# A change to a kernel

A Trainium2 kernel in raw Bass. Each change is traced through the code before it is run; then its result is given, and at the end why.

## The inputs

From the reference program:

~~~python
D_MODEL = 1024
BATCH = 1
SEQ = 128
DEPTH = 2
DEC_BATCH = 1
DEC_SEQ = 512
PAST_LEN = 128
GRID_W = 64
HEAD_DIM = 64
MLA_HEADS = 6
MLA_Q_LORA = 256
MLA_KV_LORA = 128
MLA_NOPE = 64
MLA_ROPE = 32
MLA_V = 64
NA_HEADS = 4
NA_WIN_ROWS = 8
NA_WIN_COLS = 16
GQA_HEADS = 6
GQA_KV_HEADS = 2
MIX_W = MLA_HEADS * MLA_V + NA_HEADS * HEAD_DIM + GQA_HEADS * HEAD_DIM
D_FF = -(-8 * D_MODEL // (3 * 256)) * 256
ROPE_THETA = 10000.0
Q_BLOCK = 128
EPS = 1e-6
NEG_INF = -1e30
OFF_CKV = MLA_Q_LORA
OFF_KROPE = OFF_CKV + MLA_KV_LORA
OFF_NA = OFF_KROPE + MLA_ROPE
OFF_GQA = OFF_NA + 3 * NA_HEADS * HEAD_DIM
OFF_GK = OFF_GQA + GQA_HEADS * HEAD_DIM
OFF_GV = OFF_GK + GQA_KV_HEADS * HEAD_DIM
IN_COLS = OFF_GV + GQA_KV_HEADS * HEAD_DIM
kernel_name = 'hybrid_mla_natten_gqa_diffusion_step'
~~~

The reference program's inputs, by name, type and shape:

~~~text
x_prompt: float32 [1, 128, 1024]
x_sample: float32 [1, 512, 1024]
cache_mla_ckv: float32 [1, 2, 128, 128]
cache_mla_krope: float32 [1, 2, 128, 32]
cache_na_k: float32 [1, 2, 128, 4, 64]
cache_na_v: float32 [1, 2, 128, 4, 64]
cache_gqa_k: float32 [1, 2, 128, 2, 64]
cache_gqa_v: float32 [1, 2, 128, 2, 64]
c: float32 [1, 1024]
c_ctx: float32 [1024]
w_ada: float32 [2, 1024, 6144]
b_ada: float32 [2, 6144]
norm_mix_g: float32 [2, 1024]
norm_ffn_g: float32 [2, 1024]
w_in: float32 [2, 1024, 1824]
mla_q_norm_g: float32 [2, 256]
mla_kv_norm_g: float32 [2, 128]
w_q_up: float32 [2, 256, 576]
w_kv_up: float32 [2, 128, 768]
na_rpb: float32 [2, 4, 15, 31]
gqa_q_norm_g: float32 [2, 64]
gqa_k_norm_g: float32 [2, 64]
w_out: float32 [2, 1024, 1024]
w_gate: float32 [2, 1024, 2816]
w_up: float32 [2, 1024, 2816]
w_down: float32 [2, 2816, 1024]
final_norm_g: float32 [1024]
~~~

## The kernel

This version passes the check below. Parts that the changes do not touch are left out, as marked.

~~~python
from contextlib import ExitStack
import concourse.bass as bass
from concourse import mybir
F32 = mybir.dt.float32
F32R = mybir.dt.float32r
ALU = mybir.AluOpType
ACT = mybir.ActivationFunctionType
AX = mybir.AxisListType
P = 128
DM = 1024
KD = DM // P
LAT, CTX, T = 512, 128, 640
HALF = T // 2
# ... lines 14 to 27 left out
FB = 2816 // 256
# ... lines 29 to 38 left out
SEVEN = {1: 0}
QB = FB - 1
A11, S3, S2, S1, A22, A12, S4 = range(7)
PRODUCTS = [(0, A11, "B11", True), (1, S2, "t2", True), (2, S3, "T3", True), (3, S1, "t1", True),
            (0, A12, "B21", False), (2, A22, "T4", False), (3, S4, "B22", False)]
# ... lines 44 to 50 stand in the diff
MLA_SCALE = 96.0 ** -0.5
HD_SCALE = 0.125
HEADS = [("na", h) for h in range(4)] + [("mla", h) for h in range(6)] + [("gqa", h) for h in range(6)]
PAIR_TILE = [3, 4, 0, 1, 2, 5, 6, 7]
NH = len(HEADS)
NP = NH // 2
# ... lines 57 to 169 left out
def build(nc, a, out):
    ctx = ExitStack()
    with ctx:
        def sem(name):
            return ctx.enter_context(nc.semaphore(name))
        def sb(name, shape, dt=F32, scope=ctx):
            return scope.enter_context(nc.sbuf_tensor(name, shape, dt))
        x = sb("x", [P, KD, T])
        s0 = ExitStack()
# ... lines 179 to 192 stand in the diff
        rstd = sb("rstd", [P, T])
        rms5 = sb("rms5", [P, NT])
# ... lines 195 to 235 left out
        act2 = sb("act2", [P, 2, 2, T], F32R, s13)
        wlo = sb("wlo", [P, 14, 512], F32R, s13)
        whi = sb("whi", [P, 14, 512], F32R, s13)
        dlo = sb("dlo", [P, 2, DM], F32R, s13)
        dhi = sb("dhi", [P, 2, DM], F32R, s13)
# ... lines 241 to 245 left out
        wraw = sb("wraw", [P, 14, 512], F32, s14)
        sb("pad_whi", [P, 14, 512], F32, s14)
        draw = sb("draw", [P, 2, DM], F32, s14)
# ... lines 249 to 291 left out
        Q = sb("Q", [P, 2, 2, T], F32R)
# ... lines 293 to 295 left out
        V = sb("V", [P, 2, 2, 6, 192], F32R)
# ... lines 297 to 301 left out
        ps = ctx.enter_context(nc.psum_tensor("ps", [P, 8, 512], F32))
# ... lines 303 to 383 left out
        y_ps = sem("y_ps")
        x_done = sem("x_done")
# ... lines 386 to 392 left out
        gu_ps = sem("gu_ps")
        sl_ready = sem("sl_ready")
        mm_ready = sem("mm_ready")
        act_hi = sem("act_hi")
        act_ready = sem("act_ready")
        first_in = [sem(f"first_in{i}") for i in range(3)]
        first_hi = sem("first_hi")
        first_ready = sem("first_ready")
        quarter_in = [sem(f"quarter_in{i}") for i in range(2)]
        sum_in = [sem(f"sum_in{i}") for i in range(2)]
# ... lines 403 to 405 left out
        product_ps = [sem(f"product_ps{i}") for i in range(2)]
        p1_out = [sem(f"p1_out{i}") for i in range(2)]
        joined = [sem(f"joined{i}") for i in range(2)]
# ... lines 409 to 411 left out
        silu_ready = sem("silu_ready")
        m_ready = sem("m_ready")
        piece_hi = sem("piece_hi")
        piece_ready = sem("piece_ready")
        down_in = sem("down_in")
        down_hi = sem("down_hi")
        down_ready = sem("down_ready")
# ... lines 419 to 427 left out
        XD = KD + FB * KD
# ... lines 429 to 478 left out
        def window(eng, l, h):
            v = a["rpb"][l, h, :]
            src = bass.AP(tensor=v.tensor, offset=v.offset, ap=[[15, 16], [1, 8], [1, WIN]])
            eng.dma_start(win[:, 0:WIN], src).then_inc(win_in if h else win_first, 16)
        def norm_unit(po, l, u):
# ... lines 484 to 492 left out
            po.tensor_scalar(t, t, rinv[:, u:u + 1], 1.0, ALU.mult, ALU.mult).then_inc(p_ready, 1)
        def flat(bank):
            return ps[:, bank:bank + 2, :].rearrange("p a b -> p (a b)")
        def h_of(l, nrm, k):
            if nrm and l in SEVEN:
                return h_all[:, k % 4, 2 * (k // 4):2 * (k // 4) + 2, :].rearrange("p a b -> p (a b)")
# ... lines 499 to 508 stand in the diff
        @block.sync
        def _(sp):
            def quarters(l, m, b, after):
                src = a["gate_q" if m == 0 else "up_q"][SEVEN[l], b]
                s = 7 * m
                if after is not None:
                    sp.wait_ge(product_ps[m], after + 3)
                    sp.wait_ge(sum_in[m], 32 * (SEVEN[l] * QB + b - 1))
                sp.dma_start(wraw[:, s + A11:s + S2 + 1], src[0].unsqueeze(1).broadcast_to([P, 3, 512])).then_inc(quarter_in[m], 16)
                if after is not None:
                    sp.wait_ge(product_ps[m], after + 6)
                sp.dma_start(wraw[:, s + S1:s + A22 + 1], src[3].unsqueeze(1).broadcast_to([P, 2, 512])).then_inc(quarter_in[m], 16)
                sp.dma_start(wraw[:, s + A12], src[1]).then_inc(quarter_in[m], 16)
            def down_load(l, b):
                sp.dma_start(draw[:], a["w_down"][l, b * 256:(b + 1) * 256, :].rearrange("(j p) n -> p j n", p=P)).then_inc(down_in, 16)
            def ada_load(l, t):
                dst, arrived, _, _ = ada_slot(l, t)
# ... lines 526 to 529 left out
                sp.dma_start(dst, a["w_adaT"][l, t * P:(t + 1) * P, :]).then_inc(arrived, 16)
# ... lines 531 to 535 left out
            for l in range(DEPTH):
# ... lines 537 to 598 left out
                for o in range(KD):
# ... lines 600 to 607 left out
                            for t in GATE[:2]:
                                ada_load(l, t)
                    if o == 3 and l in SEVEN:
# ... lines 611 to 617 stand in the diff
                        sp.dma_start(gw_raw[:, 0], a["w_gate"][l, :, 0:256].rearrange("(k p) n -> p k n", p=P)).then_inc(gw_in, 16)
                        sp.dma_start(gw_raw[:, 1], a["w_up"][l, :, 0:256].rearrange("(k p) n -> p k n", p=P)).then_inc(gw_in, 16)
                        sp.dma_start(dw_raw[:], a["w_down"][l, 0:256, :].rearrange("(j p) n -> p j n", p=P)).then_inc(dw_in, 16)
# ... lines 621 to 623 left out
                if l + 1 < DEPTH:
                    sp.wait_ge(y_ps, l * XD + KD)
                    for t in AHEAD[0]:
                        ada_load(l + 1, t)
                for b in range(1, FB) if l in SEVEN else ():
                    n = SEVEN[l] * QB + b - 1
                    if b == 1:
                        sp.wait_ge(gu_ps, l * FB * 8 + 8)
# ... lines 632 to 639 stand in the diff
                    sp.dma_start(gw_raw[:, 0], a["w_gate"][l, :, b * 256:(b + 1) * 256].rearrange("(k p) n -> p k n", p=P)).then_inc(gw_in, 16)
                    sp.dma_start(gw_raw[:, 1], a["w_up"][l, :, b * 256:(b + 1) * 256].rearrange("(k p) n -> p k n", p=P)).then_inc(gw_in, 16)
                    sp.wait_ge(dw_ready, l * FB + b)
                    sp.dma_start(dw_raw[:], a["w_down"][l, b * 256:(b + 1) * 256, :].rearrange("(j p) n -> p j n", p=P)).then_inc(dw_in, 16)
# ... lines 644 to 653 left out
        def _(pe):
            def split_mm(dst, lh, ll, rh, rl, start, stop):
                pe.matmul(dst, lh, rh, start=start, stop=False, skip_group_check=True)
                pe.matmul(dst, lh, rl, start=False, stop=False, skip_group_check=True)
                return pe.matmul(dst, ll, rh, start=False, stop=stop, skip_group_check=True)
            def token_sums(n, tile, first, last):
                bank = NORM_BANK[n]
                for t in range(NT):
                    m = pe.matmul(ps[:, bank, 2 * t:2 * t + 2], tile[:, t * P:(t + 1) * P], ones[:, 0:2],
                                  start=first and t == 0, stop=last, skip_group_check=True)
# ... lines 664 to 693 left out
            def misc_step(l, what, g):
# ... lines 695 to 710 left out
                if what == "Qa" or (what == "Ka" and kind != "mla") or what in ("Qb", "QKb"):
                    ts_ = range(4) if what in ("Qa", "Ka") else [4]
                    for t in ts_:
                        o0 = (t % 4) * P
# ... lines 715 to 740 left out
                else:
                    tiles = [0, 1, 2, 3] if what == "Va" else [4, 5]
                    for n, t in enumerate(tiles):
                        k0 = {4: 640, 5: LAT}.get(t, t * P)
                        src = [wkv[:, q, h * P:(h + 2) * P].rearrange("p (a b) -> p a b", a=2)[:, :, 64:P] for q in range(2)]
# ... lines 746 to 785 left out
            for l in range(DEPTH):
# ... lines 787 to 939 left out
                def out_product(o, j, k):
                    cols = slice(j * HALF, (j + 1) * HALF)
                    return split_mm(ps[:, 2 + 2 * (o % 3) + j, 0:HALF], wo[:, o % 2, 0, k, :], wo[:, o % 2, 1, k, :],
                                    hT[:, k, 0, cols], hT[:, k, 1, cols], k == 0, k == KD - 1)
                last = PAIR_TILE[NP - 1]
# ... lines 945 to 972 left out
                def gate_up(j, w, hf_, k):
                    cols = slice(hf_ * HALF, (hf_ + 1) * HALF)
                    if l in SEVEN:
                        ll, lh = (v[:, k % 4 * P:(k % 4 + 1) * P] for v in first_slot(w, j, k // 4))
# ... lines 977 to 1003 left out
                def ffn_block(b, first):
# ... lines 1005 to 1014 left out
                    base = (l * FB + b) * 4
                    def down(o, j, hf_):
                        cols = slice(hf_ * HALF, (hf_ + 1) * HALF)
                        return split_mm(ps[:, 2 * (o % 4) + hf_, 0:HALF], dw[:, 0, j, o * P:(o + 1) * P],
                                        dw[:, 1, j, o * P:(o + 1) * P], act[:, j, 0, cols], act[:, j, 1, cols],
                                        j == 0, j == 1)
# ... lines 1021 to 1031 left out
                    for o in range(3):
                        down(o, 1, 1).then_inc(y_ps, 1)
                    for o in range(3, KD):
                        if o >= 4:
                            pe.wait_ge(x_done, l * XD + 1 + KD + b * KD + o - 3)
# ... lines 1037 to 1039 left out
                        m.then_inc(y_ps, 1)
# ... lines 1041 to 1047 left out
                def products(m, n):
                    for i, (bank, slot, name, start) in enumerate(PRODUCTS):
                        if i == 0:
                            pe.wait_ge(quarter_ready[m], 4 * n + 1)
                        elif i == 1:
                            pe.wait_ge(quarter_ready[m], 4 * n + 3)
                        elif i == 4:
                            pe.wait_ge(quarter_ready[m], 4 * n + 4)
                            pe.wait_ge(p1_out[m], n + 1)
                        elif i == 5:
                            pe.wait_ge(joined[m], 5 * n + 2)
                        elif i == 6:
                            pe.wait_ge(joined[m], 5 * n + 3)
                        for k in range(4):
                            cols = slice(k * P, (k + 1) * P)
# ... lines 1063 to 1114 stand in the diff
                        ffn_block(b, False)
                end_norm(2 * l + 2)
        @block.scalar
        def _(sc):
            def square(n, x_first, k):
                sc.wait_ge(x_done, x_first + k)
                if n % 2:
                    if k >= 2:
                        sc.wait_ge(acc_dve, n // 2 * (KD - 2) + max(1, k - 2))
                    dst = sq[:, k % 2]
                else:
                    if k >= 4:
                        sc.wait_ge(acc_pool, (n // 2 - 1) * (POOLED - 1) + max(1, k - 4))
                    dst = sq4[:, k % 4]
                sc.activation(dst, x[:, k], ACT.Square).then_inc(sq_ready, 1)
# ... lines 1130 to 1134 left out
            def rms(n):
                sc.wait_ge(ss_done, n + 1)
                sums = ps[:, NORM_BANK[n], 0:2 * NT].rearrange("p (t a) -> p t a", a=2)[:, :, 0]
                sc.activation(rms5[:], sums, ACT.Sqrt, scale=1.0 / DM, bias=eps[:]).then_inc(rms_ready, 1)
            def modulated(l, nrm):
                base = l * 2 * KD + nrm * KD
# ... lines 1141 to 1169 left out
            def misc_hi_part(l, what, g):
# ... lines 1171 to 1174 left out
                hi = 96 if kind == "mla" else 64
# ... lines 1176 to 1192 left out
                else:
# ... lines 1194 to 1197 left out
                    dst = v_slots(pair, 0, t0, n)
# ... lines 1199 to 1217 left out
            def exponentials(l, u):
# ... lines 1219 to 1224 left out
                if i == 4:
                    if g >= 4:
                        sc.wait_ge(pT_ps, l * TS + T_AT[("TP", g // 2 - 2)] + 1)
                    src, dst = ps[:, bk, 0:P], probs_p[:, g % 4, :]
                elif kind == "na":
                    w = (NA_M[i][1] - NA_M[i][0] + 2) * P
                    src, dst = ps[:, bk, 0:w], probs[:, g % 2, i, 0:w]
                else:
                    src = ps[:, bk:bk + 2, 0:HALF]
                    dst = probs[:, g % 2, i, :].rearrange("p (a b) -> p a b", a=2)
                sign = -1.0 if kind == "na" and i < 4 else 1.0
                sc.activation(dst, src, ACT.Exp, scale=sign, bias=negmax[:, u:u + 1], accum_out=rsum[:, u:u + 1]).then_inc(exp_done, 1)
            for l in range(DEPTH):
# ... lines 1238 to 1317 left out
                for s in SCHED:
# ... lines 1319 to 1353 left out
                    elif s[0] == "V":
# ... lines 1355 to 1360 left out
                        for dst, src, _ in v_sources(g, 0):
                            i = sc.activation(dst, src, ACT.Copy)
                        i.then_inc(v_hi, 1)
                for o in range(1, KD):
# ... lines 1365 to 1367 left out
                    if o >= 3:
                        square(2 * l + 1, l * XD + 2, o - 3)
                    if o == 1 and l + 1 < DEPTH:
                        sc.wait_ge(cond_in, 32)
                        sc.activation(silu_f[:], silu_f[:], ACT.Silu).then_inc(silu_done, 1)
                        sc.activation(warm[:, 1:2], eps[:], ACT.Sqrt)
                def gw_split(b, j):
                    cols = slice(j * P, (j + 1) * P)
                    for w in range(2):
                        sc.activation(gw[:, w, 0, :, cols], gw_raw[:, w, :, cols], ACT.Copy).then_inc(gw_hi, 1)
                if l in SEVEN:
                    sc.wait_ge(first_in[0], 16 * SEVEN[l] + 16)
                    sc.activation(whi[:, 7:11], wraw[:, 7:11], ACT.Copy).then_inc(first_hi, 1)
# ... lines 1381 to 1387 stand in the diff
                    gw_split(0, 1)
                for k in range(5, KD):
                    square(2 * l + 1, l * XD + 2, k)
                rms(2 * l + 1)
                modulated(l, 1)
                sc.activation(warm[:, 0:1], eps[:], ACT.Silu)
                def ffn_block(b, last):
                    base = (l * FB + b) * 4
                    for j in range(2):
                        for hf_ in range(2):
                            sc.wait_ge(gu_ps, base * 2 + 4 * j + hf_ + 1)
                            sc.activation(sl[:, hf_], ps[:, 4 * j + hf_, 0:HALF], ACT.Silu).then_inc(sl_ready, 1)
                        if j == 0:
                            sc.wait_ge(dw_in, 16 * (l * FB + b) + 16)
                            sc.wait_ge(y_ps, l * XD + KD + b * KD)
                            sc.activation(dw[:, 0], dw_raw[:], ACT.Copy).then_inc(dw_hi, 1)
                        for hf_ in range(2):
                            sc.wait_ge(mm_ready, base + 2 * j + hf_ + 1)
                            sc.activation(act[:, j, 0, hf_ * HALF:(hf_ + 1) * HALF], mm[:, hf_], ACT.Copy).then_inc(act_hi, 1)
                        if not last:
                            if j == 0:
                                sc.wait_ge(gw_in, 32 * (l * FB + b) + 64)
                            sc.wait_ge(gu_ps, base * 2 + 4 * j + 4)
                            gw_split(b + 1, j)
                def quarter_split(m, n, e):
                    if e == 0:
                        sc.wait_ge(quarter_in[m], 48 * n + 48)
                    elif e < 3:
                        sc.wait_ge(sum_in[m], 32 * n + 16 * e)
                    else:
                        sc.wait_ge(s4_done[m], n + 1)
                    g = slice(SPLITS[e].start + 7 * m, SPLITS[e].stop + 7 * m, SPLITS[e].step)
                    sc.activation(whi[:, g], wraw[:, g], ACT.Copy).then_inc(quarter_hi[m], 1)
                def p1_copy(m, n):
                    sc.wait_ge(product_ps[m], 7 * n + 1)
                    sc.activation(temp((UP_T if m else GATE_T)["U2"]), ps[:, 4 * m, 0:HALF], ACT.Copy).then_inc(p1_out[m], 1)
                def silu_of(n, e):
                    dst = temp(GATE_T[PIECES[e]])
                    if e == 1:
                        sc.wait_ge(product_ps[0], 7 * n + 5)
                        i = sc.activation(dst, ps[:, 0, 0:HALF], ACT.Silu)
                    else:
                        sc.wait_ge(joined[0], 5 * n + (3 if e == 0 else e + 2))
                        i = sc.activation(dst, dst, ACT.Silu, scale=1.0 if e == 3 else -1.0)
                    i.then_inc(silu_ready, 1)
                def piece(n, e):
                    j, hf_ = PIECES[e]
                    sc.wait_ge(m_ready, 4 * n + e + 1)
# ... lines 1436 to 1456 stand in the diff
                    if not last:
                        quarter_split(0, n + 1, 1)
                    piece(n, 0)
                    piece(n, 1)
                    if not last:
                        quarter_split(0, n + 1, 2)
                    piece(n, 2)
# ... lines 1464 to 1470 stand in the diff
                    quarter_split(0, n0, 0)
                    sc.wait_ge(hs_raw, 2 * SEVEN[l] + 1)
                    for c in (0, 2):
                        i = sc.activation(hS1[:, :, c], hS1_f[:, :, c + 1], ACT.Copy)
                    i.then_inc(hs_hi, 1)
                    sc.wait_ge(hs_raw, 2 * SEVEN[l] + 2)
# ... lines 1477 to 1491 stand in the diff
                    seven_block(FB - 1, n0 + QB - 1, False, True)
                else:
# ... lines 1494 to 1497 left out
                if l + 1 < DEPTH:
                    sc.wait_ge(gu_ps, (l + 1) * FB * 8)
                    wi_split(l + 1, 0)
                if l not in SEVEN:
                    sc.wait_ge(act_ready, (l + 1) * FB * 4 + 1)
                for k in range(KD):
                    square(2 * l + 2, (l + 1) * XD + 1 - KD + 1, k)
                rms(2 * l + 2)
        @block.vector
        def _(ve):
            def f(t):
                return t.bitcast(F32)
            def lo(dst, src, hi):
                return ve.tensor_tensor(dst, src, f(hi), ALU.subtract)
# ... lines 1512 to 1551 left out
            def modulated(l, nrm):
                base = l * 2 * KD + nrm * KD
# ... lines 1554 to 1575 left out
            def residual(l, y, o, banks, part):
                ve.wait_ge(y_ps, y)
                for hf_, c0, c1, q in ((0, 0, HALF, 0), (1, HALF, LAT, 0), (1, LAT, T, 1)):
                    s0 = c0 - hf_ * HALF
                    i = ve.scalar_tensor_tensor(out=x[:, o, c0:c1], in0=ps[:, banks + hf_, s0:s0 + c1 - c0],
                                                scalar=mod[:, l, part * KD + o, q:q + 1], in1=x[:, o, c0:c1],
                                                op0=ALU.mult, op1=ALU.add)
                i.then_inc(x_done, 1)
            def cached_keys(l, g):
                kind, h = HEADS[g]
                gb, (kb, new_keys) = g % 2, key_slot(g)
                if kind == "na":
                    n, src, r = g, kc_na[0:64, h, :], slice(0, 64)
                elif kind == "gqa" and new_keys:
                    n, src, r = 6 + kb, kc_g[0:64, h // 3, :], slice(0, 64)
                elif kind == "mla" and h < 2:
                    n, src, r = g, kc_pe[64:96, :], slice(64, 96)
# ... lines 1593 to 1600 left out
            def misc_lo_part(l, what, g):
# ... lines 1602 to 1605 left out
                if what in ("Qa", "Qb", "QKb"):
                    c0, c1 = (0, LAT) if what == "Qa" else (LAT, T)
                    if kind == "mla":
                        r, dst, scale = slice(0, 96), Q[0:96, gb, 1, c0:c1], MLA_SCALE
                    else:
                        r, dst, scale = slice(0, 64), Q[64:P, gb, 0, c0:c1], HD_SCALE
# ... lines 1612 to 1647 left out
            for l in range(DEPTH):
# ... lines 1649 to 1726 left out
                for s in SCHED:
                    if s[0] == "S":
# ... lines 1729 to 1739 left out
                        else:
                            src = ps[:, bk, 0:P] if i == 4 else ps[:, bk:bk + 2, 0:HALF]
# ... lines 1742 to 1780 left out
                for o in range(1, KD):
# ... lines 1782 to 1785 left out
                    if o >= 1:
                        residual(l, l * XD + o, o - 1, 2 + 2 * ((o - 1) % 3), 2)
# ... lines 1788 to 1791 left out
                def gate_lo(b, j):
                    cols = slice(j * P, (j + 1) * P)
                    ve.wait_ge(gw_hi, 4 * (l * FB + b) + 2 * j + 1)
                    lo(gw[:, 0, 1, :, cols], gw_raw[:, 0, :, cols], gw[:, 0, 0, :, cols]).then_inc(gate_ready, 1)
                def up_lo(b, j):
                    cols = slice(j * P, (j + 1) * P)
                    ve.wait_ge(gw_hi, 4 * (l * FB + b) + 2 * j + 2)
                    lo(gw[:, 1, 1, :, cols], gw_raw[:, 1, :, cols], gw[:, 1, 0, :, cols]).then_inc(up_ready, 1)
                def down_lo(b):
                    ve.wait_ge(dw_hi, l * FB + b + 1)
# ... lines 1802 to 1810 stand in the diff
                    gate_lo(0, 0)
                    gate_lo(0, 1)
# ... lines 1813 to 1818 left out
                residual(l, l * XD + KD, KD - 1, 2 + 2 * ((KD - 1) % 3), 2)
# ... lines 1820 to 1827 left out
                def ffn_block(b, last):
                    base = (l * FB + b) * 4
                    def gated(j, hf_):
                        ve.wait_ge(sl_ready, base + 2 * j + hf_ + 1)
                        ve.wait_ge(gu_ps, base * 2 + 4 * j + 2 + hf_ + 1)
                        ve.wait_ge(act_ready, base + (hf_ + 1 if j else 0) + 1)
                        ve.tensor_tensor(mm[:, hf_], sl[:, hf_], ps[:, 4 * j + 2 + hf_, 0:HALF], ALU.mult).then_inc(mm_ready, 1)
                    def act_lo(j, hf_):
                        ve.wait_ge(act_hi, base + 2 * j + hf_ + 1)
                        cols = slice(hf_ * HALF, (hf_ + 1) * HALF)
                        lo(act[:, j, 1, cols], mm[:, hf_], act[:, j, 0, cols]).then_inc(act_ready, 1)
                    ahead = AHEAD[b] if l + 1 < DEPTH else []
                    for j in range(2):
# ... lines 1841 to 1848 left out
                        if not last:
                            gate_lo(b + 1, j)
                            up_lo(b + 1, j)
                    for o in range(KD):
                        residual(l, l * XD + KD + b * KD + o + 1, o, 2 * (o % 4), 5)
                    for t in ahead[4:] if b else ahead:
                        ada(l + 1, t)
                def quarter_lo(m, n, e):
                    ve.wait_ge(quarter_hi[m], 4 * n + e + 1)
                    g = slice(SPLITS[e].start + 7 * m, SPLITS[e].stop + 7 * m, SPLITS[e].step)
                    lo(wlo[:, g], wraw[:, g], whi[:, g]).then_inc(quarter_ready[m], 1)
                def fourth_sum(m, n):
# ... lines 1861 to 1867 stand in the diff
                    at = UP_T if m else GATE_T
                    u2 = temp(at["U2"])
                    if e == 0:
                        ve.wait_ge(p1_out[m], n + 1)
                    ve.wait_ge(product_ps[m], 7 * n + (2, 3, 4, 6, 7)[e])
                    if e in (1, 2):
                        ve.wait_ge(joined[m], 5 * n + e)
# ... lines 1875 to 1882 left out
                    i.then_inc(joined[m], 1)
                def gated_piece(n, e):
                    t, u = temp(GATE_T[PIECES[e]]), temp(UP_T[PIECES[e]])
                    ve.wait_ge(silu_ready, 4 * n + e + 1)
                    if e == 1:
                        ve.wait_ge(product_ps[1], 7 * n + 5)
                        i = ve.tensor_tensor(u, t, ps[:, 4, 0:HALF], ALU.mult)
                    else:
                        ve.wait_ge(joined[1], 5 * n + (3 if e == 0 else e + 2))
                        if e == 3:
                            i = ve.tensor_tensor(u, t, u, ALU.mult)
                        else:
                            i = ve.scalar_tensor_tensor(out=u, in0=t, scalar=-1.0, in1=u, op0=ALU.mult, op1=ALU.mult)
                    i.then_inc(m_ready, 1)
                def piece_lo(n, e):
                    j, hf_ = PIECES[e]
                    cols = slice(hf_ * HALF, (hf_ + 1) * HALF)
                    ve.wait_ge(piece_hi, 4 * n + e + 1)
# ... lines 1901 to 1907 stand in the diff
                                                    op0=ALU.mult, op1=ALU.add)
# ... lines 1909 to 1915 stand in the diff
                    ve.tensor_tensor(hS1_f[:, :, 1], B11, B12, ALU.subtract).then_inc(dve_own, 1)
                    ve.tensor_tensor(hS1_f[:, :, 3], B22, B12, ALU.subtract).then_inc(hs_raw, 1)
                    ve.wait_ge(dve_own, DEPTH * NT + 2 * SEVEN[l] + 1)
                    ve.wait_ge(hs_raw, 2 * SEVEN[l] + 1)
                    ve.scalar_tensor_tensor(out=B12, in0=hS1_f[:, :, 1], scalar=-1.0, in1=B22, op0=ALU.mult,
                                            op1=ALU.subtract).then_inc(dve_own, 1)
                    ve.wait_ge(dve_own, DEPTH * NT + 2 * SEVEN[l] + 2)
                    ve.scalar_tensor_tensor(out=B21, in0=B12, scalar=-1.0, in1=B21, op0=ALU.mult,
# ... lines 1924 to 1973 stand in the diff
                    join(1, n, 1)
                    join(1, n, 2)
                    gated_piece(n, 0)
                    if not last:
                        fourth_sum(0, n + 1)
                    gated_piece(n, 1)
                    piece_lo(n, 0)
                    join(1, n, 3)
                    gated_piece(n, 2)
                    piece_lo(n, 1)
                    if not last:
                        quarter_lo(0, n + 1, 2)
                    join(1, n, 4)
                    gated_piece(n, 3)
                    piece_lo(n, 2)
                    piece_lo(n, 3)
                    if not last:
                        quarter_lo(0, n + 1, 3)
                if l in SEVEN:
# ... lines 1993 to 1999 stand in the diff
                    for b in range(FB):
                        ffn_block(b, b == FB - 1)
# ... lines 2002 to 2009 left out
            for k in range(KD):
                ve.scalar_tensor_tensor(out=x[:, k], in0=x[:, k], scalar=fin_g[:, k:k + 1], in1=spread(),
                                        op0=ALU.mult, op1=ALU.mult).then_inc(y_ready, 1)
        @block.gpsimd
        def _(po):
            def rotate_step(j, own, n, d, view, cos, sin, tmp):
# ... lines 2016 to 2019 left out
                if j < 2:
                    return po.tensor_tensor(t4[:, :, :, j, :], halves[:, :, :, 1 - j, :],
                                            s4[:, :, j, :].unsqueeze(1).broadcast_to([P, n, 2, w]), ALU.mult).then_inc(pool_own, 1)
                if j == 2:
                    po.wait_ge(pool_own, own + 2)
                    return po.tensor_tensor(view, view, cos.unsqueeze(1).broadcast_to([P, n, d]), ALU.mult).then_inc(pool_own, 1)
# ... lines 2026 to 2043 left out
            for l in range(DEPTH):
# ... lines 2045 to 2077 left out
                for s in SCHED:
                    if s[0] == "BM":
# ... lines 2080 to 2086 left out
                        for n in range(4):
                            m0, m1 = NA_M[n]
                            cols = (m1 - m0 + 1) * 16
                            kc0 = 16 * (m0 - n) + 16
                            w = win[:]
                            src = bass.AP(tensor=w.tensor, offset=w.offset + WIN - 1 - 15 * kc0,
# ... lines 2093 to 2123 left out
                def sums(m, b):
                    n = SEVEN[l] * QB + b - 1
                    src = a["gate_q" if m == 0 else "up_q"][SEVEN[l], b]
# ... lines 2127 to 2157 left out
    return rope, mask, np.eye(P, dtype=np.float32)
# ... lines 2159 to 2210 left out
~~~

## The check

Each version is built for the chip and then run in the instruction-level simulator with its race detector on. The run must end, and the outputs must be finite and agree with the reference within bounds. A version can fail by a data race, a semaphore race, a deadlock, NaN or inf, wrong values, a read of memory that it has not written, or a refusal by the build. The simulator fills memory that was never written with NaN and refuses most reads of bytes that still belong to an earlier tile.

## Change 1, to the kernel above

~~~diff
--- before.py
+++ after.py
@@ -44,7 +44,8 @@
 SPLITS = [slice(A11, A22 + 1, 4), slice(S3, S1 + 1, 2), slice(S2, S2 + 1), slice(A12, S4 + 1)]
 PIECES = [(1, 1), (0, 0), (1, 0), (0, 1)]
 DOWN_BANK = [4, 6, 0, 2]
-NORM_BANK = [5, 3, 1, 3, 5]
+END_BANK = [0, 2, 4, 6]
+NORM_BANK = [5, 3, 1, 3, 1]
 POOLED = 5
 KEYS = 768
 WIN = 713
@@ -179,14 +180,6 @@
         pT3 = sb("pT3", [P, 2, 512], F32R, s0)
         still = sb("still", [P, 512], F32R, s0)
         s0.close()
-        s10 = ExitStack()
-        xlo = sb("xlo", [P, 512], F32R, s10)
-        xhi = sb("xhi", [P, 512], F32R, s10)
-        first_m = sb("first_m", [P, 3, HALF], F32, s10)
-        s10.close()
-        s11 = ExitStack()
-        xraw = sb("xraw", [P, 512], F32, s11)
-        s11.close()
         ada_w = sb("ada_w", [P, 2, DM])
         mod = sb("mod", [P, DEPTH, NADA, 2])
         coef = sb("coef", [P, 2, KD, 2])
@@ -499,10 +492,10 @@
             return hf[:, k % 2]
         def first_slot(w, j, kh):
             n = 4 * w + 2 * j + kh
-            return (xlo[:], xhi[:]) if n == 7 else (wlo[:, 7 + n], whi[:, 7 + n])
-        def first_piece(j, hf_):
-            n = 2 * j + hf_
-            return rstd[:, HALF:T] if n == 3 else first_m[:, n]
+            n = S4 if n == 7 else 7 + n
+            return wlo[:, n], whi[:, n]
+        def first_piece(hf_):
+            return rstd[:, hf_ * HALF:(hf_ + 1) * HALF]
         def temp(n):
             return rstd[:, 0:HALF] if n == 8 else hT_f[:, n // 2, n % 2, HALF:T]
         GATE_T, UP_T = {(0, 1): 0, (1, 1): 1, (1, 0): 2, (0, 0): 3, "U2": 8}, {(0, 1): 4, (1, 1): 5, (1, 0): 6, (0, 0): 7, "U2": 4}
@@ -611,7 +604,7 @@
                         gate, up = a["gate_q"][SEVEN[l], 0], a["up_q"][SEVEN[l], 0]
                         sp.dma_start(wraw[:, 7:11], gate.rearrange("q p n -> p q n")).then_inc(first_in[0], 16)
                         sp.dma_start(wraw[:, 11:14], up[0:3].rearrange("q p n -> p q n")).then_inc(first_in[1], 16)
-                        sp.dma_start(xraw[:], up[3]).then_inc(first_in[2], 16)
+                        sp.dma_start(wraw[:, S4], up[3]).then_inc(first_in[2], 16)
                         quarters(l, 0, 1, None)
                         down_load(l, 0)
                     elif o == 3:
@@ -632,8 +625,15 @@
                     quarters(l, 1, b, 7 * (n - 1) if b > 1 else None)
                     if b + 1 < FB:
                         quarters(l, 0, b + 1, 7 * n)
-                    sp.wait_ge(y_ps, l * XD + KD + KD * b)
-                    down_load(l, b)
+                    if b + 1 < FB:
+                        sp.wait_ge(y_ps, l * XD + KD + KD * b)
+                        down_load(l, b)
+                    else:
+                        sp.wait_ge(product_ps[0], 7 * n + 4)
+                        sp.wait_ge(sum_in[0], 32 * (n + 1))
+                        sp.wait_ge(down_hi, SEVEN[l] * FB + b)
+                        sp.dma_start(wraw[:, 0:4], a["w_down"][l, b * 256:(b + 1) * 256, :].rearrange("(j p) (h n) -> p j h n", p=P, h=2)
+                                     ).then_inc(down_in, 16)
                 for b in () if l in SEVEN else range(1, FB):
                     sp.wait_ge(gate_ready, 2 * (l * FB + b))
                     sp.wait_ge(up_ready, 2 * (l * FB + b))
@@ -1063,52 +1063,83 @@
                             i_ = split_mm(ps[:, 4 * m + bank, 0:HALF], whi[:, 7 * m + slot, cols], wlo[:, 7 * m + slot, cols],
                                           moving(name, 0, k), moving(name, 1, k), start and k == 0, k == 3)
                         i_.then_inc(product_ps[m], 1)
-                def seven_down(b, last):
-                    n = SEVEN[l] * QB + b - 1
-                    def down(o, j, hf_):
-                        cols = slice(hf_ * HALF, (hf_ + 1) * HALF)
-                        c0 = 0 if hf_ else 512 - HALF
-                        return split_mm(ps[:, DOWN_BANK[o % 4] + hf_, c0:c0 + HALF], dhi[:, j, o * P:(o + 1) * P],
-                                        dlo[:, j, o * P:(o + 1) * P], act2[:, j, 0, cols], act2[:, j, 1, cols], j == 0, j == 1)
-                    pe.wait_ge(down_ready, SEVEN[l] * FB + b + 1)
-                    early = 0
-                    if last:
-                        pe.wait_ge(piece_ready, 4 * n + 3)
-                        early = 1
-                        for j in range(2):
-                            down(0, j, 0)
-                        pe.wait_ge(x_done, l * XD + 1 + KD + b * KD)
-                        pe.wait_ge(piece_ready, 4 * n + 4)
-                    elif isinstance(b, int) and b == 0:
-                        pe.wait_ge(act_ready, l * FB * 4 + 5)
+                def down(bank, o, j, hf_, first, at_end=False):
+                    cols = slice(hf_ * HALF, (hf_ + 1) * HALF)
+                    c0 = 0 if hf_ else 512 - HALF
+                    if at_end:
+                        ll, lh = (v[:, 2 * j + o // 4, o % 4 * P:(o % 4 + 1) * P] for v in (wlo, whi))
                     else:
-                        pe.wait_ge(piece_ready, 4 * n + 4)
-                    for o in range(KD):
-                        if o == 2 and not last:
-                            pe.wait_ge(silu_ready, 4 * n + 6)
-                        if o == 3 and not last:
-                            pe.wait_ge(joined[0], 5 * n + 10)
+                        ll, lh = dlo[:, j, o * P:(o + 1) * P], dhi[:, j, o * P:(o + 1) * P]
+                    return split_mm(ps[:, bank[o % 4] + hf_, c0:c0 + HALF], lh, ll, act2[:, j, 0, cols], act2[:, j, 1, cols],
+                                    j == first, j != first)
+                def down_from(o0, b, bank, at_end):
+                    for o in range(o0, KD):
                         if o >= 4:
                             pe.wait_ge(x_done, l * XD + 1 + KD + b * KD + o - 3)
-                        for hf_ in range(early if o == 0 else 0, 2):
+                        for hf_ in range(1 if at_end and o == 3 else 0, 2):
                             for j in range(2):
-                                m = down(o, j, hf_)
+                                m = down(bank, o, j, hf_, 0, at_end)
                         m.then_inc(y_ps, 1)
-                def seven_block(b, n, first):
-                    if not first:
-                        pe.wait_ge(x_done, l * XD + 1 + KD + (b - 1) * KD)
+                def first_down():
+                    base = l * FB * 4
+                    pe.wait_ge(down_ready, SEVEN[l] * FB + 1)
+                    pe.wait_ge(act_ready, base + 3)
+                    for o in range(3):
+                        if o == 2:
+                            pe.wait_ge(sl_ready, base + 4)
+                        for hf_ in range(2):
+                            down(END_BANK, o, 0, hf_, 0)
+                    pe.wait_ge(act_ready, base + 4)
+                    for o in range(3):
+                        down(END_BANK, o, 1, 0, 0)
+                    pe.wait_ge(act_ready, base + 5)
+                    for o in range(3):
+                        down(END_BANK, o, 1, 1, 0).then_inc(y_ps, 1)
+                    down_from(3, 0, END_BANK, False)
+                def next_down(b, n):
+                    pe.wait_ge(down_ready, SEVEN[l] * FB + b + 1)
+                    pe.wait_ge(piece_ready, 4 * n + 4)
+                    for o in range(4):
+                        if o == 2:
+                            pe.wait_ge(silu_ready, 4 * n + 6)
+                        if o == 3:
+                            pe.wait_ge(joined[0], 5 * n + 10)
+                        for hf_ in range(2):
+                            for j in range(2):
+                                m = down(DOWN_BANK, o, j, hf_, 0)
+                        m.then_inc(y_ps, 1)
+                    down_from(4, b, DOWN_BANK, False)
+                def last_down(b, n):
+                    pe.wait_ge(down_ready, SEVEN[l] * FB + b + 1)
+                    pe.wait_ge(x_done, l * XD + 1 + KD + b * KD)
+                    pe.wait_ge(piece_ready, 4 * n + 3)
+                    for o in range(4):
+                        for j in range(2):
+                            down(END_BANK, o, j, 0, 0, True)
+                    for o in range(3):
+                        down(END_BANK, o, 1, 1, 1, True)
+                    pe.wait_ge(piece_ready, 4 * n + 4)
+                    for o in range(3):
+                        down(END_BANK, o, 0, 1, 1, True).then_inc(y_ps, 1)
+                    down_from(3, b, END_BANK, True)
+                def seven_block(b, n):
+                    pe.wait_ge(x_done, l * XD + 1 + KD + (b - 1) * KD)
                     products(0, n)
-                    seven_down(b - 1, False)
+                    next_down(b - 1, n - 1)
                     pe.wait_ge(x_done, l * XD + 1 + KD + (b - 1) * KD + 6)
                     products(1, n)
                 if l in SEVEN:
+                    n0 = SEVEN[l] * QB
                     first_gate_up()
-                    pe.wait_ge(mm_ready, l * FB * 4 + 2)
+                    first_down()
+                    pe.wait_ge(x_done, l * XD + 1 + KD + 6)
                     pe.wait_ge(hs_ready, 2 * SEVEN[l] + 2)
-                    seven_block(1, SEVEN[l] * QB, True)
+                    products(0, n0)
+                    pe.wait_ge(x_done, l * XD + 1 + KD + KD)
+                    products(1, n0)
                     with pe.Fori(2, FB) as b:
-                        seven_block(b, b + (SEVEN[l] * QB - 1), False)
-                    seven_down(FB - 1, True)
+                        seven_block(b, b + (n0 - 1))
+                    last_down(FB - 1, n0 + QB - 1)
                 else:
                     ffn_block(0, True)
                     with pe.Fori(1, FB) as b:
@@ -1381,7 +1412,7 @@
                     sc.wait_ge(first_in[1], 16 * SEVEN[l] + 16)
                     sc.activation(whi[:, 11:14], wraw[:, 11:14], ACT.Copy).then_inc(first_hi, 1)
                     sc.wait_ge(first_in[2], 16 * SEVEN[l] + 16)
-                    sc.activation(xhi[:], xraw[:], ACT.Copy).then_inc(first_hi, 1)
+                    sc.activation(whi[:, S4], wraw[:, S4], ACT.Copy).then_inc(first_hi, 1)
                 else:
                     sc.wait_ge(gw_in, 32 * l * FB + 32)
                     gw_split(0, 0)
@@ -1436,21 +1467,27 @@
                     sc.activation(act2[:, j, 0, hf_ * HALF:(hf_ + 1) * HALF], temp(UP_T[j, hf_]), ACT.Copy).then_inc(piece_hi, 1)
                 def down_split(b):
                     sc.wait_ge(down_in, 16 * (SEVEN[l] * FB + b) + 16)
-                    sc.activation(dhi[:], draw[:], ACT.Copy).then_inc(down_hi, 1)
+                    if isinstance(b, int) and b == FB - 1:
+                        sc.activation(whi[:, 0:4], wraw[:, 0:4], ACT.Copy).then_inc(down_hi, 1)
+                    else:
+                        sc.activation(dhi[:], draw[:], ACT.Copy).then_inc(down_hi, 1)
                 def seven_block(b, n, first, last):
                     if not first:
                         sc.wait_ge(joined[0], 5 * n)
                         sc.wait_ge(m_ready, 4 * n)
                     p1_copy(0, n)
-                    quarter_split(1, n, 0)
+                    for e in range(4 if first else 1):
+                        quarter_split(1, n, e)
                     silu_of(n, 0)
                     silu_of(n, 1)
                     silu_of(n, 2)
                     silu_of(n, 3)
-                    for e in range(1, 4):
+                    for e in range(4 if first else 1, 4):
                         quarter_split(1, n, e)
                     if not last:
                         quarter_split(0, n + 1, 0)
+                    if last:
+                        down_split(b)
                     if not first:
                         sc.wait_ge(piece_ready, 4 * n)
                     p1_copy(1, n)
@@ -1464,7 +1501,7 @@
                     piece(n, 3)
                     if not last:
                         quarter_split(0, n + 1, 3)
-                    down_split(b)
+                        down_split(b)
                 if l in SEVEN:
                     n0, base = SEVEN[l] * QB, l * FB * 4
                     down_split(0)
@@ -1477,15 +1514,18 @@
                     for c in (0, 3):
                         i = sc.activation(hS2[:, :, c], h_all[:, :, 1 if c == 0 else 2], ACT.Copy)
                     i.then_inc(hs_hi, 1)
-                    for e in range(1, 4):
-                        quarter_split(0, n0, e)
+                    quarter_split(0, n0, 1)
                     for j in range(2):
                         for hf_ in range(2):
                             sc.wait_ge(gu_ps, base * 2 + 4 * j + hf_ + 1)
-                            sc.activation(first_piece(j, hf_), ps[:, 4 * j + hf_, 0:HALF], ACT.Silu).then_inc(sl_ready, 1)
+                            if j:
+                                sc.wait_ge(act_ready, base + hf_ + 2)
+                            sc.activation(first_piece(hf_), ps[:, 4 * j + hf_, 0:HALF], ACT.Silu).then_inc(sl_ready, 1)
                         for hf_ in range(2):
                             sc.wait_ge(mm_ready, base + 2 * j + hf_ + 1)
-                            sc.activation(act2[:, j, 0, hf_ * HALF:(hf_ + 1) * HALF], first_piece(j, hf_), ACT.Copy).then_inc(act_hi, 1)
+                            sc.activation(act2[:, j, 0, hf_ * HALF:(hf_ + 1) * HALF], first_piece(hf_), ACT.Copy).then_inc(act_hi, 1)
+                    quarter_split(0, n0, 2)
+                    quarter_split(0, n0, 3)
                     seven_block(1, n0, True, False)
                     with sc.Fori(2, FB - 1) as b:
                         seven_block(b, b + (n0 - 1), False, False)
@@ -1802,9 +1842,8 @@
                     lo(dw[:, 1], dw_raw[:], dw[:, 0]).then_inc(dw_ready, 1)
                 def first_lo(e):
                     ve.wait_ge(first_hi, 3 * SEVEN[l] + e + 1)
-                    g = (slice(7, 11), slice(11, 14))[e] if e < 2 else None
-                    dst, src, hi = (wlo[:, g], wraw[:, g], whi[:, g]) if e < 2 else (xlo[:], xraw[:], xhi[:])
-                    lo(dst, src, hi).then_inc(first_ready, 1)
+                    g = (slice(7, 11), slice(11, 14), slice(S4, S4 + 1))[e]
+                    lo(wlo[:, g], wraw[:, g], whi[:, g]).then_inc(first_ready, 1)
                 if l in SEVEN:
                     first_lo(0)
                 else:
@@ -1861,7 +1900,7 @@
                     ve.wait_ge(sum_in[m], 32 * n + 32)
                     if n > SEVEN[l] * QB:
                         ve.wait_ge(product_ps[m], 7 * n)
-                    elif m:
+                    else:
                         ve.wait_ge(gu_ps, l * FB * 8 + 8)
                     ve.tensor_tensor(wraw[:, 7 * m + S4], wraw[:, 7 * m + S2], wraw[:, 7 * m + A12], ALU.add).then_inc(s4_done[m], 1)
                 def join(m, n, e):
@@ -1901,7 +1940,7 @@
                     lo(act2[:, j, 1, cols], temp(UP_T[j, hf_]), act2[:, j, 0, cols]).then_inc(piece_ready, 1)
                 def seven_residual(b, o):
                     ve.wait_ge(y_ps, l * XD + KD + b * KD + o + 1)
-                    y = flat(DOWN_BANK[o % 4])
+                    y = flat((DOWN_BANK if 0 < b < FB - 1 else END_BANK)[o % 4])
                     for c0, c1, q in ((0, LAT, 0), (LAT, T, 1)):
                         i = ve.scalar_tensor_tensor(out=x[:, o, c0:c1], in0=y[:, 512 - HALF + c0:512 - HALF + c1],
                                                     scalar=mod[:, l, 5 * KD + o, q:q + 1], in1=x[:, o, c0:c1],
@@ -1909,7 +1948,10 @@
                     i.then_inc(x_done, 1)
                 def down_part(b):
                     ve.wait_ge(down_hi, SEVEN[l] * FB + b + 1)
-                    lo(dlo[:], draw[:], dhi[:]).then_inc(down_ready, 1)
+                    if b == FB - 1:
+                        lo(wlo[:, 0:4], wraw[:, 0:4], whi[:, 0:4]).then_inc(down_ready, 1)
+                    else:
+                        lo(dlo[:], draw[:], dhi[:]).then_inc(down_ready, 1)
                 def other_operands():
                     B11, B12, B21, B22 = (h_all[:, :, c] for c in range(4))
                     ve.wait_ge(h_ready, l * 2 * KD + 2 * KD)
@@ -1924,50 +1966,79 @@
                                             op1=ALU.subtract).then_inc(hs_raw, 1)
                     ve.wait_ge(hs_hi, 2 * SEVEN[l] + 1)
                     lo(hS1[:, :, 1::2], hS1_f[:, :, 1::2], hS1[:, :, 0::2]).then_inc(hs_ready, 1)
+                def other_lo():
                     ve.wait_ge(hs_hi, 2 * SEVEN[l] + 2)
                     lo(hS2[:, :, 1:3], h_all[:, :, 1:3], hS2[:, :, 0::3]).then_inc(hs_ready, 1)
                 def seven_first():
                     base, n0 = l * FB * 4, SEVEN[l] * QB
+                    def first_product(j, hf_):
+                        ve.wait_ge(sl_ready, base + 2 * j + hf_ + 1)
+                        ve.wait_ge(gu_ps, base * 2 + 4 * j + 2 + hf_ + 1)
+                        ve.tensor_tensor(first_piece(hf_), first_piece(hf_), ps[:, 4 * j + 2 + hf_, 0:HALF], ALU.mult).then_inc(mm_ready, 1)
+                    def first_act(j, hf_):
+                        ve.wait_ge(act_hi, base + 2 * j + hf_ + 1)
+                        lo(act2[:, j, 1, hf_ * HALF:(hf_ + 1) * HALF], first_piece(hf_),
+                           act2[:, j, 0, hf_ * HALF:(hf_ + 1) * HALF]).then_inc(act_ready, 1)
                     other_operands()
+                    first_product(0, 0)
+                    first_product(0, 1)
                     down_part(0)
+                    first_act(0, 0)
+                    first_act(0, 1)
+                    first_product(1, 0)
                     quarter_lo(0, n0, 0)
+                    first_product(1, 1)
+                    first_act(1, 0)
+                    first_act(1, 1)
+                    other_lo()
+                    seven_residual(0, 0)
                     quarter_lo(0, n0, 1)
+                    seven_residual(0, 1)
                     fourth_sum(0, n0)
+                    seven_residual(0, 2)
                     quarter_lo(0, n0, 2)
+                    seven_residual(0, 3)
                     quarter_lo(0, n0, 3)
-                    for j in range(2):
-                        for hf_ in range(2):
-                            ve.wait_ge(sl_ready, base + 2 * j + hf_ + 1)
-                            ve.wait_ge(gu_ps, base * 2 + 4 * j + 2 + hf_ + 1)
-                            ve.tensor_tensor(first_piece(j, hf_), first_piece(j, hf_), ps[:, 4 * j + 2 + hf_, 0:HALF],
-                                             ALU.mult).then_inc(mm_ready, 1)
-                        for hf_ in range(2):
-                            cols = slice(hf_ * HALF, (hf_ + 1) * HALF)
-                            ve.wait_ge(act_hi, base + 2 * j + hf_ + 1)
-                            lo(act2[:, j, 1, cols], first_piece(j, hf_), act2[:, j, 0, cols]).then_inc(act_ready, 1)
+                    for o in range(4, KD):
+                        seven_residual(0, o)
                 def seven_block(b, last):
                     n = SEVEN[l] * QB + b - 1
+                    def residual(o):
+                        if b > 1:
+                            seven_residual(b - 1, o)
                     join(0, n, 0)
                     quarter_lo(1, n, 0)
+                    if b == 1:
+                        quarter_lo(1, n, 1)
+                        fourth_sum(1, n)
                     join(0, n, 1)
                     join(0, n, 2)
                     if b > 1:
                         down_part(b - 1)
+                    else:
+                        quarter_lo(1, n, 2)
+                        quarter_lo(1, n, 3)
                     join(0, n, 3)
                     join(0, n, 4)
-                    seven_residual(b - 1, 0)
-                    quarter_lo(1, n, 1)
-                    seven_residual(b - 1, 1)
-                    fourth_sum(1, n)
-                    seven_residual(b - 1, 2)
-                    quarter_lo(1, n, 2)
-                    seven_residual(b - 1, 3)
-                    quarter_lo(1, n, 3)
-                    seven_residual(b - 1, 4)
-                    if not last:
+                    residual(0)
+                    if b > 1:
+                        quarter_lo(1, n, 1)
+                    residual(1)
+                    if b > 1:
+                        fourth_sum(1, n)
+                    residual(2)
+                    if b > 1:
+                        quarter_lo(1, n, 2)
+                    residual(3)
+                    if b > 1:
+                        quarter_lo(1, n, 3)
+                    residual(4)
+                    if last:
+                        down_part(b)
+                    else:
                         quarter_lo(0, n + 1, 0)
                     for o in range(5, KD):
-                        seven_residual(b - 1, o)
+                        residual(o)
                     join(1, n, 0)
                     if not last:
                         quarter_lo(0, n + 1, 1)
@@ -1993,7 +2064,6 @@
                     seven_first()
                     for b in range(1, FB):
                         seven_block(b, b == FB - 1)
-                    down_part(FB - 1)
                     for o in range(KD):
                         seven_residual(FB - 1, o)
                 else:
~~~

### Trace

1. Hunks in order.
- `END_BANK = [0, 2, 4, 6]` is new; `NORM_BANK[4]` goes 5 → 1.
- `xlo`, `xhi`, `first_m` and `xraw` go.
- `first_slot` puts piece 7 in slot S4 (6) of `wlo`/`whi`; `first_piece(hf_)` is a half of `rstd`.
- SP: `up[3]` goes to `wraw[:, S4]`; the last down weights go to `wraw[:, 0:4]`.
- PE: `first_down`, `next_down`, `last_down` replace `seven_down`; the first down runs before block 1's products.
- ACT: S4 split, last `down_split` in slots 0:4, all four m=1 splits early in block 1, silus gated on `act_ready`.
- DVE: `first_lo`, `fourth_sum`, residual banks, `down_part`, `other_lo`, interleaved `seven_first`, branches in `seven_block`.

2. Constants: l=1, SEVEN[1]=0, FB=11, QB=10, n=b-1 from 0 to 9. Slots are A11=0, S3=1, S2=2, S1=3, A22=4, A12=5, S4=6. The removed names have no remaining printed use.

3. Is slot 6 overwritten before the first gate/up finishes? SPLITS cover {0,4}, {1,3}, {2}, {5,6}. The quarter DMAs write 0:3, 3:5 and 5. Slot 6 is next written by `fourth_sum(0, n0)`, whose `else:` now waits `gu_ps` ≥ 96, all eight first outputs. Both `wraw[:, S4]` readers, the ACT copy and `first_lo(2)`, precede those outputs. Split 3 rewrites `whi[:, 5:7]` only after `s4_done`, and its lo follows. Closed for these lines; the waits freeing the shared region at o == 3 are left out.

4. `rstd` as scratch. The first silu waits for a `gu_ps` count, which needs the normalised operand over every k, so the norm's use of `rstd` precedes it. With base=44, `act_ready` carries an offset of one (old waits used base+5 for four pieces). Silu (1,0) waits `base + hf_ + 2` = 46, act (0,0) done; (1,1) waits 47. These cover the DVE readers. DVE issues both `first_act(0, *)` before `first_product(1, 0)`, so there is no cycle. Later `p1_copy(0, 0)` writes `rstd[:, 0:HALF]` after products that PE starts only past `act_ready` 49.

5. Banks of `first_down`. o=0 and o=1 take banks 0-3, read by the j=0 silus and products; `act_ready` 47 follows all of them. o=2 takes banks 4,5: `sl_ready` base+4 covers both j=1 silus. o=3 takes 6,7 after 49, which follows both j=1 products. Each accumulation has its own bank, because hf_ adds one; j=0 starts and j=1 stops. Three increments plus five in `down_from` give eight `y_ps`. o=4 to 7 wait `x_done` for residuals 0 to 3 on the same bank pair.

6. Deadlock in `seven_first`? Residual 0 needs y 1, available after 49, and all four acts come earlier on DVE. `quarter_lo(0, n0, 1)` matches an ACT split before the silus; splits 2 and 3 follow the act copies. `fourth_sum(0)` sits after residual 1 and needs only sums and `gu_ps`, so ACT's split 3 is released. `other_lo` supplies the second `hs_ready` before products. Products(0,0) need residuals 0-5 for banks 0-3 (o=4,5), and `+ 6` gives that; products(1,0) need all eight, and `+ KD` gives it. Closed.

7. Block 1. ACT does p1_copy, then all m=1 splits; split 3 needs `s4_done[1]`. DVE does join(0,0,0), lo 0, lo 1, then `fourth_sum(1)`, which is before it needs split 2. The sum needs `sum_in[1]` 32 and gu. The SP load for m=1 precedes its wait on `product_ps[0]`, so no printed cycle appears. The Pool waits inside `sums` are left out.

8. Suspicion: block 0's residuals now finish before the joins of n=0, so at b=2 `pe.wait_ge(x_done, ... + (b - 1) * KD)` is already met. Does products(0,1) overwrite banks 0-3 while they are still read? Product i=0 also waits `quarter_ready[0]` ≥ 5, that is `quarter_lo(0, 1, 0)`. On DVE that comes after join(0,0,4), the last DVE read. It waits `quarter_hi`, which ACT raises after `silu_of(0, 3)`, thus after `silu_of(0, 1)` read bank 0. Per the Trainium skill both engines' queues are strict FIFO, and the increments here fire on completion. Products(1,1) follow `next_down`'s `piece_ready` 4, after all join(1,0) reads. The lost ordering is replaced.

9. Middle trip b=5, n=4: `next_down(4, 3)` waits piece 16, silu 18, joined 25. Silu 18 means silu_of(4,0) and (4,1), so banks 0 and 1 are read; joined 25 means all five joins, so banks 2,3 are read. o=4,5 reuse 4-7 after residuals 0,1. Products(1,4) wait six residuals, matching o=4,5 on banks 4-7. The next products(0) wait for all of that block's residuals, so o=6,7 are safe.

10. Last load, b=10, n=9. Destination `[P, 4, 512]`, source `[P, 2, 2, 512]`: is the rank difference refused? `window` already sends a `[16, 8, WIN]` source to `win[:, 0:WIN]` with 128 rows, so a rank difference alone is not refused. Slot 2*j + h matches the reader's `2 * j + o // 4`. `product_ps[0]` ≥ 67 means products A11, S2, S3, S1 are done: slots 0-3 of whi/wlo are read, and quarter_lo 0-2 are done, so raw slots 0-4 are read. `fourth_sum(0,9)`, reading raw slot 2, precedes `quarter_lo(0,9,2)` on DVE. `sum_in[0]` ≥ 320 is the exact total. `down_hi` ≥ 10 orders the earlier `down_in` counts; the eleventh load reaches 176.

11. Does that load deadlock? `down_hi` 10 is raised at the end of ACT's block 9. The first four products of n=9 need nothing from block 10's `down_split`. ACT waits 176 after its m=1 splits; DVE's `down_part(9)` needs only 10, then `down_part(10)` gets 11. In the ACT loop b is a register, so only the integer call with b=10 takes the new branch.

12. `last_down`: after `piece_ready` 39, pieces (1,1), (0,0), (1,0) exist. DVE order puts join(1,9,4) and the other PSUM reads before piece_lo(9,2). hf_=0 for o=0..3 uses both j; then (1,1) with first=1 starts, and (0,1) after piece 40 stops. o=3 hf_=1 is finished in `down_from`, whose `range(1, 2)` applies only to o=3. Eight `y_ps` result. Blocks 0 and 10 residuals select END_BANK, agreeing with PE.

13. Norm bank: the old bank 5 belonged to o=4 (4,5); the new bank 1 belongs to o=4 (0,1), as layer 0 has with NORM_BANK[2]=1 and `2 * (o % 4)`. A wait by residual index in the hidden `end_norm` would stay right.

14. No fault found. The riskiest access is products(0,1) over banks 0-3 after the early residuals; `pe.wait_ge(quarter_ready[m], 4 * n + 1)` closes it through DVE and ACT order. The remaining doubt is the hidden Pool waits and region-freeing waits. The forecast is a pass.

Verdict before the run: it passes the check (chance of passing: 82 in 100).

### Result

The version passed the check. It also gave the right result on a Trainium2 chip.

## Why change 1 passed

A near version failed with a semaphore race:

~~~text
SemaphoreRace: SP (I-537) increments semaphore 237:down_in from 160 to 176 and is not ordered after Activation (I-10352)'s wait for it >= 160, which can be met by SP (I-528) (incremented it to 160) and also by this update: on hardware the wait may pass after either.
~~~

From that version to this one:

~~~diff
--- before.py
+++ after.py
@@ -632,4 +632,5 @@
                         sp.wait_ge(product_ps[0], 7 * n + 4)
                         sp.wait_ge(sum_in[0], 32 * (n + 1))
+                        sp.wait_ge(down_hi, SEVEN[l] * FB + b)
                         sp.dma_start(wraw[:, 0:4], a["w_down"][l, b * 256:(b + 1) * 256, :].rearrange("(j p) (h n) -> p j h n", p=P, h=2)
                                      ).then_inc(down_in, 16)
@@ -1476,10 +1477,11 @@
                         sc.wait_ge(m_ready, 4 * n)
                     p1_copy(0, n)
-                    quarter_split(1, n, 0)
+                    for e in range(4 if first else 1):
+                        quarter_split(1, n, e)
                     silu_of(n, 0)
                     silu_of(n, 1)
                     silu_of(n, 2)
                     silu_of(n, 3)
-                    for e in range(1, 4):
+                    for e in range(4 if first else 1, 4):
                         quarter_split(1, n, e)
                     if not last:
@@ -2007,18 +2009,28 @@
                     join(0, n, 0)
                     quarter_lo(1, n, 0)
+                    if b == 1:
+                        quarter_lo(1, n, 1)
+                        fourth_sum(1, n)
                     join(0, n, 1)
                     join(0, n, 2)
                     if b > 1:
                         down_part(b - 1)
+                    else:
+                        quarter_lo(1, n, 2)
+                        quarter_lo(1, n, 3)
                     join(0, n, 3)
                     join(0, n, 4)
                     residual(0)
-                    quarter_lo(1, n, 1)
+                    if b > 1:
+                        quarter_lo(1, n, 1)
                     residual(1)
-                    fourth_sum(1, n)
+                    if b > 1:
+                        fourth_sum(1, n)
                     residual(2)
-                    quarter_lo(1, n, 2)
+                    if b > 1:
+                        quarter_lo(1, n, 2)
                     residual(3)
-                    quarter_lo(1, n, 3)
+                    if b > 1:
+                        quarter_lo(1, n, 3)
                     residual(4)
                     if last:
~~~

The easiest place to break is the new last load. Every printed load of layer 1's down weights raises `down_in` by 16, and ACT waits for 160 before it splits block 9. In the old kernel, `sp.wait_ge(y_ps, l * XD + KD + KD * b)` stood before the load of block 10. Those outputs need `down_ready` ≥ 10, hence `down_hi` ≥ 10, hence ACT past its wait.

The change gives the last load its own branch, which waits for products and sums instead. `product_ps[0]` ≥ 67 and `sum_in[0]` ≥ 320 protect raw slots 0 to 3. They do not cover ACT's wait, because the four products need only splits 0 to 2 of n=9, and ACT issues `quarter_split(0, n + 1, 3)` and then `down_split(b)` after those. The near version lacked a wait here, and its message names this pair: an increment of `down_in` from 160 to 176 not ordered after Activation's wait for 160.

`sp.wait_ge(down_hi, SEVEN[l] * FB + b)` asks for 10, which ACT reaches only with the split of block 9, after that wait. Hunk 1 supplies this line. The other differences reorder m=1 work in block 1 and do not enter the message.

The message gives the rule, except that an increment ordered after the increments that the wait counted is safe too. The Trainium skill's DMA page adds that two transfers in flight on one semaphore can let a wait pass before the first has landed. The near version on a chip: not run.

The trace in hindsight. Step 10 decided the point that the near version shows: "`down_hi` ≥ 10 orders the earlier `down_in` counts", with 176 as the eleventh total. Step 11 showed that this wait makes no cycle: 10 is raised at the end of ACT's block 9.

Step 14 ranked products(0,1) as the riskiest access. That access is closed as step 8 says, but the near version broke at the load of step 10.

Step 9's "banks 0 and 1 are read" rests partly on the left-out lines of `join`. Step 13 rests on the hidden `end_norm`, and steps 3 and 7 on hidden region-freeing and Pool waits. Step 10's rank question was argued by likeness to `window`. The pass settles these for the simulator, and the chip run gave the right result.

To carry over. When a DMA that counts on a shared semaphore moves to a branch with other waits, check that it is still ordered after the consumer's wait for the previous count, or after the increments which that wait counts, as well as after the readers of its destination.
